# A change to a kernel

A Trainium2 kernel in raw Bass. Each change is traced through the code before it is run; then its result is given, and at the end why.

## The inputs

From the reference program:

~~~python
D_MODEL = 1024
BATCH = 1
SEQ = 256
DEPTH = 2
MIX_WIDTH = D_MODEL
GM_HEADS = 4
GM_WIDTH = MIX_WIDTH // 2
GM_HEAD_DIM = GM_WIDTH // GM_HEADS
GM_CHUNK = 128
GLA_HEADS = 4
GLA_WIDTH = MIX_WIDTH - GM_WIDTH
GLA_DV = GLA_WIDTH // GLA_HEADS
GLA_KEY_WIDTH = GLA_WIDTH // 2
GLA_DK = GLA_KEY_WIDTH // GLA_HEADS
GLA_GATE_RANK = 16
GLA_TAU = 16.0
GLA_CHUNK = 64
IN_COLS = 2 * GM_WIDTH + 2 * GLA_KEY_WIDTH + 2 * GLA_WIDTH + GLA_GATE_RANK
D_FF = 2816
N_EXPERTS = 8
TOP_K = 2
D_FF_EXPERT = 3584
N_DENSE = (DEPTH + 1) // 2
N_MOE = DEPTH // 2
LN_EPS = 1e-5
RMS_EPS = 1e-6
DEEPNORM_ALPHA = (2 * DEPTH) ** 0.25
DEEPNORM_BETA = (8 * DEPTH) ** -0.25
GRID_W = 64
HEAD_DIM = 64
A_HEADS = 8
A_KV_HEADS = 2
B_HEADS = 8
B_KV_HEADS = 2
C_HEADS = D_MODEL // HEAD_DIM
Q_BLOCK = 128
WINDOW = 128
NA_KH = 8
NA_KW = 16
MEM_TOKENS = 256
MEM_HEADS = 4
MEM_HEAD_DIM = D_MODEL // MEM_HEADS
D_FF_2 = 256 * ((8 * D_MODEL // 3 + 255) // 256)
ROPE_THETA = 10000.0
N_ODD = DEPTH // 2
def setup_inputs(seed=0):
    out = dict(first_inputs(seed))
    for name, value in second_inputs(seed + 1).items():
        if name != "x":
            out[name + "_2"] = value
    return out
def setup_inputs(seed=0):
    import zlib
    import numpy as np
    out = dict(_drawn_inputs(seed))
    spreads = {}
    factors = {'gm_ln_b': 8.0,
     'gla_ba': 4.957,
     'ab_q_gain_2': 8.0,
     'ab_k_gain_2': 8.0,
     'ab_sink_2': 8.0,
     'c_rpb_2': 8.0}
    for name, (base, spread) in spreads.items():
        noise = np.random.default_rng([zlib.crc32(name.encode()), seed]).standard_normal(out[name].shape)
        drawn = base * np.exp(spread * noise) if base else spread * noise
        out[name] = __import__('jax').numpy.asarray(drawn.astype(out[name].dtype))
    for name, factor in factors.items():
        out[name] = (out[name] * factor).astype(out[name].dtype)
    return out
~~~

## The kernel

This version passes the check below. Parts that the changes do not touch are left out, as marked.

~~~python
import numpy as np
import concourse.bass as bass
from concourse import mybir
P = 128
F32 = mybir.dt.float32
F32R = mybir.dt.float32r
ALU = mybir.AluOpType
ACT = mybir.ActivationFunctionType
AX = mybir.AxisListType
T = 256
TT = T // P
D = 1024
# ... lines 13 to 24 left out
HD = 64
# ... lines 26 to 38 left out
AHEAD = 4
CONST = {}
def build_constants():
    cols = []
    def add(name, a):
        a = np.asarray(a, np.float32).reshape(P, -1)
        start = sum(c.shape[1] for c in cols)
        CONST[name] = (start, a.shape[1])
        cols.append(a)
    eye = np.eye(P, dtype=np.float32)
    add("identity", eye)
# ... lines 50 to 65 left out
    e = np.arange(N_EXP)
    add("earlier_expert", np.tile((e[None, :] < e[:, None]).astype(np.float32).reshape(1, -1), (P, 1)))
    return np.concatenate(cols, axis=1)
CONST_ARRAY = build_constants()
class Steps:
    def __init__(self, nc, name, counted, by=1):
        self.sem = nc.alloc_semaphore(name)
        self.known = counted.get(name, {})
        self.made = {}
        self.value = 0
        self.by = by
    def step(self, *keys):
        self.value += self.by
        for key in keys:
            assert key not in self.made, key
            self.made[key] = self.value
        return self.sem, self.by
    def same(self, key, made):
        self.made[key] = self.made[made]
    def at(self, *key):
        if self.known:
            return self.sem, self.known[key]
        return self.sem, 1
class Queue:
    def __init__(self, eng):
        self.eng = eng
        self.passed = {}
    def wait_ge(self, sem, value):
        if self.passed.get(sem, 0) < value:
            self.passed[sem] = value
            self.eng.wait_ge(sem, value)
class Program:
    def __init__(self, nc, a, out, counted):
        self.nc, self.a, self.out = nc, a, out
        self.pe, self.act, self.dve = Queue(nc.tensor), Queue(nc.scalar), Queue(nc.vector)
        self.pool, self.sp = Queue(nc.gpsimd), Queue(nc.sync)
        self.all_steps = {}
        self.counted = counted
        self.t = self.steps("tensor_results")
        self.rounded = self.steps("weights_rounded")
        self.s = self.steps("scalar_results")
        self.split = self.steps("weights_split")
        self.v = self.steps("vector_results")
        self.g = self.steps("gpsimd_results")
        self.landed = [self.steps(f"slot{i}_landed", 16) for i in range(RING)]
        self.x_landed = self.steps("x_landed", 16)
        self.const_landed = self.steps("consts_landed", 16)
        self.rows_landed = self.steps("param_rows_landed", 16)
        self.small_landed = {st: self.steps(f"small_landed{st}", 16) for st in (0, 2, 3, 6, 9, 10)}
        self.norm_g_landed = self.steps("norm_gain_landed", 16)
        self.gain_landed = self.steps("gains_landed", 16)
        self.stored = self.steps("stores", 16)
        self.place_memory()
        self.plan_slots()
    def steps(self, name, by=1):
        self.all_steps[name] = made = Steps(self.nc, name, self.counted, by)
        return made
    def place_memory(self):
        nc = self.nc
        base = (nc.sbuf_base + 31) // 32 * 32
        at = [base]
        def put(name, shape, dt=F32):
            words = int(np.prod(shape[1:]))
            offset = at[0]
            at[0] += (words * 4 + 31) // 32 * 32
            return nc.alloc_sbuf_tensor_at(name, shape, dt, offset=offset)
        def over(name, shape, dt, offset):
            return nc.alloc_sbuf_tensor_at(name, shape, dt, offset=offset)
        x_at = at[0]
        self.x_hi = put("x_hi", [P, KT, T], F32R)
        self.x_lo = put("x_lo", [P, KT, T], F32R)
        self.rows = put("x_rows", [P, TT, D])
        gain_at = at[0]
        self.gain = put("gain_bias", [P, 2, D])
        self.consts = put("consts", [P, CONST_ARRAY.shape[1]])
        self.params = put("param_rows", [P, P])
        self.cols = put("param_cols", [P, P])
        self.pickT = put("pickT", [P, TT, P], F32R)
        self.stats = put("stats", [P, TT, 2, 6])
        self.mv = put("mean_var", [P, TT, 2])
        self.rstd = put("rstd", [P, TT])
        self.minus_half = put("minus_half", [P, 32])
        small_at = at[0]
        self.small = put("small", [P, 512])
        self.place = put("slot_of_token", [P, TT, N_EXP])
        self.chosen = put("chosen", [P, TT, N_EXP])
        self.slot_gate = put("slot_gate", [P, 1])
        self.overflow = put("overflow", [P, 1], mybir.dt.int32)
        self.biggest = put("largest_count", [P, 1])
        self.sink = put("sink", [P, 8])
        self.gains = put("gains", [P, 2, HD])
# ... lines 157 to 239 left out
    def const(self, name):
        start, n = CONST[name]
        return self.consts[:, start:start + n]
    def plan_slots(self):
# ... lines 244 to 255 left out
        self.ring = Ring(self, self.landed, self.rounded, self.split)
        self.first_loads = {}
        for st, stage in enumerate(self.stages):
# ... lines 259 to 284 left out
        self.ring.place([st for st, stage in enumerate(self.stages) if stage[0] in ("gla", "ab", "c", "mem")])
    def plan_attention(self, st, blocks, wo, last_head):
        n = 2 * len(blocks)
        self.ring.square_blocks(st, [(w, c, kh) for w, c in blocks + [(wo, 0), (wo, 512)] for kh in range(2)])
# ... lines 289 to 295 left out
class Ring:
    def __init__(self, p, landed, rounded, split):
        self.p, self.landed, self.rounded, self.split = p, landed, rounded, split
        self.names, self.load, self.frees = [], {}, []
        self.slot, self.before = {}, {}
# ... lines 301 to 303 left out
    def square_blocks(self, st, blocks):
        for n, (w, col, kh) in enumerate(blocks):
            src = w[kh * 512:(kh + 1) * 512, col:col + 512].rearrange("(k p) n -> p k n", p=P)
            self.add((st, n), [("whole", src)])
# ... lines 308 to 312 left out
    def down(self, st, q, w_down, row):
        self.add((st, "down", q), [("rows", w_down[row:row + FC, 0:D].rearrange("(j p) n -> p j n", p=P))])
# ... lines 315 to 323 left out
        for k, (q, tt) in enumerate(order):
# ... lines 325 to 344 left out
    def place(self, mixers, slots=range(RING)):
# ... lines 346 to 348 left out
        for name in self.names:
            while True:
# ... lines 351 to 356 left out
                if holder is None:
                    free.append((self.slot[what], ("used", what)))
                else:
                    free.append((what, holder))
            self.slot[name], self.before[name] = free.pop(0)
        for what, holder in coming:
            assert holder is not None or what in self.slot
    def fetch(self, *names):
        p = self.p
        for name in names:
            i = self.slot[name]
            raw = p.raw[i]
            if self.before[name] is not None:
                p.sp.wait_ge(*p.t.at(*self.before[name]))
            views = {
                "whole": raw[:, :].rearrange("p (k n) -> p k n", k=4),
                "gate": raw[:, :].rearrange("p (k m n) -> p k m n", k=4, m=2)[:, :, 0, :],
                "up": raw[:, :].rearrange("p (k m n) -> p k m n", k=4, m=2)[:, :, 1, :],
                "rows": raw[:, :].rearrange("p (j n) -> p j n", j=2),
            }
            for view, src in self.load[name]:
                p.nc.sync.dma_start(views[view], src).then_inc(*self.landed[i].step((name, view)))
    def round(self, *names):
        p = self.p
        for name in names:
            i = self.slot[name]
            p.act.wait_ge(*self.landed[i].at(name, self.load[name][-1][0]))
            p.nc.scalar.activation(p.part_hi[i][:, :], p.raw[i][:, :], ACT.Copy).then_inc(*self.rounded.step((name,)))
    def subtract(self, *names):
        p = self.p
        for name in names:
            i = self.slot[name]
# ... lines 389 to 391 left out
    def ready(self, name):
        self.p.pe.wait_ge(*self.split.at(name))
        i = self.slot[name]
# ... lines 395 to 399 left out
def pe_turn_block(p, src, bank, *key):
    nc = p.nc
    for k in range(4):
        mm = nc.tensor.transpose(p.bank[bank][:, k * P:(k + 1) * P], src[:, k * P:(k + 1) * P], p.const("identity"))
    mm.then_inc(*p.t.step(key))
def pe_turn_rows(p, st, tt):
    p.pe.wait_ge(*p.v.at("rows", st, tt))
    for half in range(2):
        pe_turn_block(p, p.rows[:, tt, half * 512:(half + 1) * 512], 2 * tt + half, "rows_turned", st, 2 * tt + half)
# ... lines 409 to 415 left out
def pe_rows_block(p, st, n, tt, bank, hi, lo, name, x=False, between=None):
    pe = p.pe
    for kh in range(2):
        slot = (st, n + kh)
        w_hi, w_lo = p.ring.ready(slot)
        if x:
            pe.wait_ge(*p.v.at("x", st, 2 * tt + kh))
        mm = pe_four(p, p.bank[bank][:, :], hi, lo, kh, tt, w_hi, w_lo, kh == 0, kh == 1)
        if kh == 0:
            if tt == 1:
                mm.then_inc(*p.t.step(("used", slot)))
            if between is not None:
                between()
    if tt == 1:
        mm.then_inc(*p.t.step((name, st, n, tt), ("used", slot)))
    else:
        mm.then_inc(*p.t.step((name, st, n, tt)))
def pe_transposed(p, st, n, banks, hi, lo, name):
    for kh in range(2):
        slot = (st, n + kh)
        w_hi, w_lo = p.ring.ready(slot)
        for b in range(2):
            for m in (2 * b, 2 * b + 1):
                for k in range(4):
                    kk = kh * 4 + k
                    w = slice(k * 512 + m * P, k * 512 + (m + 1) * P)
                    mm = product(p.nc, p.bank[banks[b]][:, (m % 2) * T:(m % 2 + 1) * T], w_hi[:, w], w_lo[:, w],
                                 hi[:, kk, :], lo[:, kk, :], start=(kk == 0 and m % 2 == 0), stop=(kk == KT - 1))
        if kh == 0:
            mm.then_inc(*p.t.step(("used", slot)))
        else:
            mm.then_inc(*p.t.step((name, st, n), ("used", slot)))
def pe_out_part(p, st, n, tt, half, kh, hi, lo):
    slot = (st, n)
    w_hi, w_lo = p.ring.ready(slot)
    mm = pe_four(p, p.bank[2 * tt + half][:, :], hi, lo, kh, tt, w_hi, w_lo, kh == 0, kh == 1)
    made = []
    if tt == 1:
        made.append(("used", slot))
    if kh == 1:
        made.append(("acc", st, tt, half))
    if made:
        mm.then_inc(*p.t.step(*made))
def pe_out_projection(p, st, n, hi, lo):
    following = p.stages[st + 1][0]
    for tt in range(TT):
        for half in range(2):
            for kh in range(2):
                if tt == 1 and half == 1 and kh == 1 and following != "mem":
                    pe_turn_rows(p, st, 0)
                pe_out_part(p, st, n + 2 * half + kh, tt, half, kh, hi, lo)
        if tt == 0 and following == "mem":
# ... lines 468 to 479 stand in the diff
    mm.then_inc(*p.t.step(("columns",)))
    p.pe.wait_ge(*p.v.at("columns"))
def pe_ffn_up(p, st, k, q, tt, kh):
    slot = (st, "up", q, kh)
    w_hi, w_lo = p.ring.ready(slot)
    p.pe.wait_ge(*p.v.at("x", st, 2 * tt + kh))
    mm = pe_four(p, p.bank[4 + k % 2][:, :], p.x_hi, p.x_lo, kh, tt, w_hi, w_lo, kh == 0, kh == 1)
    made = []
    if kh == 1:
        made.append(("up", st, k))
    if tt == 1:
        made.append(("used", slot))
    if made:
        mm.then_inc(*p.t.step(*made))
def pe_ffn_turn(p, st, k):
    pe = p.pe
    pe.wait_ge(*p.v.at("h", st, k))
    if k >= 2:
        pe.wait_ge(*p.v.at("hT", st, k - 2))
    for j in range(2):
        mm = p.nc.tensor.transpose(p.bank[6 + k % 2][:, j * P:(j + 1) * P], p.h[k % 2][:, j * P:(j + 1) * P], p.const("identity"))
    mm.then_inc(*p.t.step(("h_turned", st, k)))
def pe_ffn_down(p, st, k, q, tt):
    slot = (st, "down", q)
    w_hi, w_lo = p.ring.ready(slot)
    p.pe.wait_ge(*p.v.at("hT", st, k))
    for j in range(2):
        for half in range(2):
            cols = slice(j * D + half * 512, j * D + (half + 1) * 512)
            mm = product(p.nc, p.bank[2 * tt + half][:, :], p.hT_hi[k % 2][:, j, :], p.hT_lo[k % 2][:, j, :],
                         w_hi[:, cols], w_lo[:, cols], start=(q == 0 and j == 0), stop=(q == NFF - 1 and j == 1))
    made = [("down", st, k)]
    if q == NFF - 1:
        made += [("acc", st, tt, 0), ("acc", st, tt, 1)]
    if tt == 1:
        made.append(("used", slot))
    mm.then_inc(*p.t.step(*made))
def pe_ffn(p, st):
    order = ffn_order()
    for k, (q, tt) in enumerate(order):
        if k >= 2:
            p.pe.wait_ge(*p.v.at("h", st, k - 2))
        pe_ffn_up(p, st, k, q, tt, 0)
        if k:
            pe_ffn_turn(p, st, k - 1)
        if k == 1 and st:
            pe_turn_rows(p, st - 1, 1)
        pe_ffn_up(p, st, k, q, tt, 1)
        if k:
            pe_ffn_down(p, st, k - 1, *order[k - 1])
    k = len(order) - 1
    pe_ffn_turn(p, st, k)
    if st + 1 < len(p.stages):
        pe_turn_rows(p, st, 0)
    pe_ffn_down(p, st, k, *order[k])
def pe_gla(p, st, layer):
    pe, nc, g = p.pe, p.nc, p.gla
# ... lines 537 to 542 stand in the diff
    pe_rows_block(p, st, 2, 1, 7, p.x_hi, p.x_lo, "vg")
    pe.wait_ge(*p.v.at("a_parts", st))
    for k in range(KT):
        mm = product(nc, p.bank[2][0:GLA_RANK, 0:T], g["a_hi"][:, k, :], g["a_lo"][:, k, :],
                     p.x_hi[:, k, :], p.x_lo[:, k, :], start=(k == 0), stop=(k == KT - 1))
    mm.then_inc(*p.t.step(("a_low_rank", st)))
    if st == 0:
        pe_columns(p)
    pe.wait_ge(*p.v.at("a_low_rank", st))
    pe.wait_ge(*p.small_landed[st].at("gm_b"))
    for dt in range(2):
        mm = nc.tensor.matmul(p.bank[3][:, dt * T:(dt + 1) * T], g["wa2"][:, dt * P:(dt + 1) * P], p.small[0:GLA_RANK, 0:T],
                              start=True, stop=True, skip_group_check=True)
    mm.then_inc(*p.t.step(("z", st)))
    pe_transposed(p, st, 4, [0, 1], p.x_hi, p.x_lo, "qk")
    for tt in range(TT):
        pe.wait_ge(*p.s.at(("u", "vg")[tt], st, 0))
        pe_rows_block(p, st, 6, tt, 4 + tt, p.x_hi, p.x_lo, "v")
    pe.wait_ge(*p.v.at("k_for_chunk", st))
    for jt in range(TT):
        for dt in range(2):
            out = p.bank[2 * jt + dt][:, :].rearrange("p (h i) -> p h i", h=2)
            for c in range(2 * jt, NCH):
                i = slice(c * GLA_CHUNK, (c + 1) * GLA_CHUNK)
                mm = nc.tensor.matmul(out[:, :, i], g["k_for_chunk"][:, c, dt, jt * P:(jt + 1) * P], g["q_heads"][:, dt, :, i],
                                      start=True, stop=True, skip_group_check=True)
    mm.then_inc(*p.t.step(("scores", st)))
    pe.wait_ge(*p.g.at("ws_masked", st))
    pe.wait_ge(*p.s.at("u", st, 1))
    for h in range(GM_HEADS):
        mm = nc.tensor.transpose(p.bank[6][:, h * P:(h + 1) * P], g["ws"][:, h, :], p.const("identity"))
    mm.then_inc(*p.t.step(("ws_turned", st)))
    def gating():
        pe.wait_ge(*p.s.at("wsT", st))
        pe.wait_ge(*p.g.at("v_normed", st, 1))
        for tt in range(TT):
            for h in range(GM_HEADS):
                mm = nc.tensor.matmul(p.bank[tt][:, h * P:(h + 1) * P], g["wsT"][:, h, :],
                                      g["vg"][:, tt, h * P:(h + 1) * P], start=True, stop=True, skip_group_check=True)
        mm.then_inc(*p.t.step(("gating", st)))
    def turn_cat(half, banks):
        for tt in range(TT):
            pe.wait_ge(*p.v.at("cat", st, half, tt))
            src = g["silu_g"] if half else g["u"]
            pe_turn_block(p, src[:, tt, :], banks[tt], "cat_turned", st, half, tt)
    pe.wait_ge(*p.s.at("vg", st, 1))
    pe_rows_block(p, st, 8, 0, 7, p.x_hi, p.x_lo, "g")
    pe.wait_ge(*p.s.at("v", st, 1))
    pe.wait_ge(*p.g.at("scores_masked", st, 1))
    for tt in range(TT):
# ... lines 593 to 599 left out
    pe_rows_block(p, st, 8, 1, 6, p.x_hi, p.x_lo, "g")
# ... lines 601 to 629 left out
def pe_turn_p(p, st, i, prob):
# ... lines 631 to 635 left out
    for qt in range(TT):
        for kt in range(TT):
            mm = nc.tensor.transpose(p.bank[b][:, kt * T + qt * P:kt * T + (qt + 1) * P],
                                     prob[i % 3][:, qt, kt * P:(kt + 1) * P], p.const("identity"))
    mm.then_inc(*p.t.step(("p_turned", st, i)))
def pe_weigh(p, st, i, hd, pT, after):
    pe, nc = p.pe, p.nc
    b, rows, parts = hd["out"]
# ... lines 644 to 646 left out
    for j in range(parts):
        for kt in range(TT):
            mm = nc.tensor.matmul(p.bank[b][rows, j * T:(j + 1) * T], hd["v"](kt, j), pT[i % 2][:, kt, :],
# ... lines 650 to 666 left out
def pe_turn_heads(p, st, kind, tile, b):
    pe, nc = p.pe, p.nc
    for tt in range(TT):
        pe.wait_ge(*p.v.at("rotated", st, kind, tt))
    for tt in range(TT):
        mm = nc.tensor.transpose(p.bank[b][:, tt * P:(tt + 1) * P],
                                 p.ab["rot"][:, tt, 2 * tile:2 * tile + 2, :].rearrange("p h d -> p (h d)"),
                                 p.const("identity"))
    mm.then_inc(*p.t.step(("heads_turned", st, kind, tile)))
def pe_ab(p, st):
# ... lines 677 to 679 left out
    pe_rows_block(p, st, 0, 0, 4, p.x_hi, p.x_lo, "proj", x=True)
    pe_rows_block(p, st, 2, 0, 5, p.x_hi, p.x_lo, "proj", between=second_rows)
    pe_rows_block(p, st, 0, 1, 6, p.x_hi, p.x_lo, "proj", x=True)
    pe_rows_block(p, st, 2, 1, 7, p.x_hi, p.x_lo, "proj")
    pe_rows_block(p, st, 4, 0, 0, p.x_hi, p.x_lo, "proj")
    pe_rows_block(p, st, 4, 1, 1, p.x_hi, p.x_lo, "proj")
# ... lines 686 to 701 left out
def pe_c(p, st):
# ... lines 703 to 705 left out
    pe_rows_block(p, st, 0, 0, 4, p.x_hi, p.x_lo, "v_att", x=True)
    pe_rows_block(p, st, 2, 0, 5, p.x_hi, p.x_lo, "v_att", between=second_rows)
    pe_rows_block(p, st, 0, 1, 6, p.x_hi, p.x_lo, "v_att", x=True)
    pe_rows_block(p, st, 2, 1, 7, p.x_hi, p.x_lo, "v_att")
    pe_transposed(p, st, 4, [0, 1], p.x_hi, p.x_lo, "qT")
    pe_transposed(p, st, 6, [2, 3], p.x_hi, p.x_lo, "qT")
    pe.wait_ge(*p.s.at("v_att", st, 1, 0))
    pe_transposed(p, st, 8, [4, 5], p.x_hi, p.x_lo, "kT")
    pe.wait_ge(*p.s.at("v_att", st, 1, 1))
    pe_transposed(p, st, 10, [6, 7], p.x_hi, p.x_lo, "kT")
    pe_attention(p, st, c_heads(p, st), [g["p0"], g["p1"], g["p2"]], [g["pT0"], g["pT1"]], {})
    pe_out_projection(p, st, 12, g["cat_hi"], g["cat_lo"])
def pe_mem(p, st):
# ... lines 719 to 723 left out
    for tt in range(TT):
        pe.wait_ge(*p.s.at("kT", st, 0, tt))
        pe_rows_block(p, st, 4, tt, 4 + tt, p.mem_hi, p.mem_lo, "v_att")
    pe_turn_rows(p, st - 1, 1)
    for tt in range(TT):
        pe.wait_ge(*p.s.at("kT", st, 1, tt))
        pe_rows_block(p, st, 6, tt, 6 + tt, p.mem_hi, p.mem_lo, "v_att")
    for n in range(4):
        pe.wait_ge(*p.v.at("x", st, n))
    for half in range(2):
        pe_transposed(p, st, 8 + 2 * half, [2 * half, 2 * half + 1], p.x_hi, p.x_lo, "qT")
    pe_attention(p, st, mem_heads(p, st), [g["p0"], g["p1"], g["p2"]], [g["pT0"], g["pT1"]], {})
    pe_out_projection(p, st, 12, g["cat_hi"], g["cat_lo"])
def pe_router(p, st):
# ... lines 738 to 742 left out
    for k in range(KT):
        mm = product(nc, p.bank[4][0:E, 0:T], p.router_hi[:, k, :], p.router_lo[:, k, :],
                     p.x_hi[:, k, :], p.x_lo[:, k, :], start=(k == 0), stop=(k == KT - 1))
    mm.then_inc(*p.t.step(("router",)))
    pe.wait_ge(*p.v.at("logitT"))
    for tt in range(TT):
        mm = nc.tensor.transpose(p.bank[5][:, tt * P:(tt + 1) * P], p.logitT[:, tt * P:(tt + 1) * P], p.const("identity"))
# ... lines 750 to 767 left out
        for tt in range(TT):
# ... lines 769 to 775 left out
    for tt in range(TT):
# ... lines 777 to 779 left out
def pe_expert_up(p, st, q):
# ... lines 781 to 785 left out
    for kh in range(2):
        slot = (st, "up", q, kh)
        w_hi, w_lo = p.ring.ready(slot)
# ... lines 789 to 793 left out
        if kh == 0:
            mm.then_inc(*p.t.step(("used", slot)))
    mm.then_inc(*p.t.step(("up", q), ("used", slot)))
def pe_expert_turn(p, q):
# ... lines 798 to 806 left out
    for j in range(2):
        mm = nc.tensor.transpose(p.bank[bank][:, j * P:(j + 1) * P], p.h[q % 2][:, j * P:(j + 1) * P], p.const("identity"))
    mm.then_inc(*p.t.step(("h_turned", q)))
def pe_expert_down(p, st, q):
    pe, nc = p.pe, p.nc
    slot, par = (st, "down", q), q % 2
    e, first = q // 14, q % 14 == 0
    w_hi, w_lo = p.ring.ready(slot)
# ... lines 815 to 822 left out
    mm.then_inc(*p.t.step(("down", q), ("used", slot)))
def pe_turn_pick(p, e):
# ... lines 825 to 827 left out
    for tt in range(TT):
        mm = nc.tensor.transpose(p.bank[7][:, tt * P:(tt + 1) * P], p.pick[:, tt, 0:P].bitcast(F32), p.const("identity"))
# ... lines 830 to 833 left out
    for tt in range(TT):
# ... lines 835 to 861 left out
def act_x(p, st, tt):
    for half in range(2):
        n = 2 * tt + half
        p.act.wait_ge(*p.t.at("rows_turned", st - 1, n))
        act_high_and(p, p.x_hi[:, half * 4:half * 4 + 4, tt * P:(tt + 1) * P],
                     p.bank[n][:, :].rearrange("p (k t) -> p k t", k=4), "x_hi", st, n)
def act_ahead(p, st, i, j):
    p.ring.round(*p.first_loads[st][i:j])
# ... lines 870 to 882 left out
def act_ffn(p, st):
# ... lines 884 to 886 left out
    for k, (q, tt) in enumerate(order):
# ... lines 888 to 891 left out
        early, late = dense_splits(p, st, k)
        p.ring.round(*early)
# ... lines 894 to 902 left out
def act_gla(p, st, layer):
# ... lines 904 to 913 left out
        for tt in range(TT):
# ... lines 915 to 942 left out
    for tt in range(TT):
# ... lines 944 to 960 left out
    for tt in range(TT):
# ... lines 962 to 968 left out
    act_ahead(p, st + 1, 0, 2)
    act_x(p, st + 1, 0)
    act_ahead(p, st + 1, 2, 4)
# ... lines 972 to 1004 left out
def act_out_projection(p, st):
    act_ahead(p, st + 1, 0, 2)
    if p.stages[st + 1][0] == "mem":
# ... lines 1008 to 1012 left out
        act_ahead(p, st + 1, 2, 4)
    else:
        act_ahead(p, st + 1, 2, 3)
        act_x(p, st + 1, 0)
        act_ahead(p, st + 1, 3, 4)
# ... lines 1018 to 1091 left out
    for tt in range(TT):
# ... lines 1093 to 1095 left out
    for tt in range(TT):
# ... lines 1097 to 1105 left out
def act_router(p, st):
# ... lines 1107 to 1113 left out
    for n in range(4):
        cols = slice(n % 2 * 512, (n % 2 + 1) * 512)
        act_high_and(p, p.n_hi[:, n // 2, cols], p.rows[:, n // 2, cols], "n_hi", n)
    alpha = p.stages[st][5]
    for n in range(4):
        x = p.rows[:, n // 2, n % 2 * 512:(n % 2 + 1) * 512]
# ... lines 1120 to 1129 left out
def act_experts(p, st, last=True):
# ... lines 1131 to 1147 left out
    for e in range(N_EXP):
# ... lines 1149 to 1155 left out
        if last and e + 1 == N_EXP:
            act_ahead(p, st + 1, 0, 1)
# ... lines 1158 to 1166 left out
def dve_x(p, st, tt):
    for half in range(2):
        n = 2 * tt + half
        at = slice(half * 4, half * 4 + 4), slice(tt * P, (tt + 1) * P)
        p.dve.wait_ge(*p.s.at("x_hi", st, n))
        dve_low(p, p.x_lo[:, at[0], at[1]], p.bank[n][:, :].rearrange("p (k t) -> p k t", k=4), p.x_hi[:, at[0], at[1]], "x", st, n)
def dve_ahead(p, st, i, j):
    p.ring.subtract(*p.first_loads[st][i:j])
def dve_sum(p, st, tt):
    dve, nc = p.dve, p.nc
    eps, alpha = p.stages[st][4:6]
    for half in range(2):
        x = p.rows[:, tt, half * 512:(half + 1) * 512]
# ... lines 1180 to 1183 left out
    for half in range(2):
# ... lines 1185 to 1188 left out
        made = nc.vector.bn_stats(p.stats[:, tt, half, :], p.rows[:, tt, half * 512:(half + 1) * 512])
# ... lines 1190 to 1195 left out
def dve_norm(p, st, tt):
    dve, nc = p.dve, p.nc
    x = p.rows[:, tt, :]
# ... lines 1199 to 1203 left out
    nc.vector.scalar_tensor_tensor(out=x, in0=x, scalar=p.rstd[:, tt:tt + 1], in1=p.gain[:, 1, :],
                                   op0=ALU.mult, op1=ALU.add).then_inc(*p.v.step(("rows", st, tt)))
# ... lines 1206 to 1208 left out
def dve_ffn(p, st):
# ... lines 1210 to 1213 left out
    for k, (q, tt) in enumerate(order):
# ... lines 1215 to 1219 left out
        early, late = dense_splits(p, st, k)
        p.ring.subtract(*early)
        if k == last - 1:
            dve_sum(p, st, 0)
        dve.wait_ge(*p.s.at("hT_hi", st, k))
        dve_low(p, p.hT_lo[k % 2][:, :, :], p.bank[6 + k % 2][:, 0:FC].rearrange("p (j t) -> p j t", j=2),
                p.hT_hi[k % 2][:, :, :], "hT", st, k)
        if k == 0 and st:
            dve_x(p, st, 1)
        if k == last - 1:
            dve_norm(p, st, 0)
        if k == last and not final:
            dve_x(p, st + 1, 0)
        p.ring.subtract(*late)
    dve_rows(p, st, 1)
def dve_gla(p, st, layer):
    dve, nc, g = p.dve, p.nc, p.gla
    slots = p.first_loads[st]
    vst = p.vstats
    rs = p.inv[:, 0:8].rearrange("p (t h) -> p t h", t=TT)
    log_a, tmp, b_cum, exp_b = g["log_a"], g["tmp_a"], g["b_cum"], g["exp_b"]
    if st:
        dve_x(p, st, 1)
    dve.wait_ge(*p.s.at("a_hi", st))
    dve_low(p, g["a_lo"][:, :, :], g["a_raw"][:, :, :], g["a_hi"][:, :, :], "a_parts", st)
    p.ring.subtract(slots[4], slots[5])
    dve.wait_ge(*p.t.at("a_low_rank", st))
    nc.vector.tensor_copy(p.small[0:GLA_RANK, 0:T], p.bank[2][0:GLA_RANK, 0:T]).then_inc(*p.v.step(("a_low_rank", st)))
    if st == 0:
        dve.wait_ge(*p.t.at("columns"))
        nc.vector.tensor_copy(p.cols[:, :], p.bank[3][:, 0:P]).then_inc(*p.v.step(("columns",)))
        dve.wait_ge(*p.v.at("columns"))
    dve.wait_ge(*p.t.at("z", st))
    for dt in range(2):
        c = 8 + 2 * layer + dt
        made = nc.vector.tensor_scalar(log_a[:, dt, :], p.bank[3][:, dt * T:(dt + 1) * T], p.cols[:, c:c + 1], None, ALU.add)
    made.then_inc(*p.v.step(("z", st)))
    dve.wait_ge(*p.s.at("abs_z", st))
    nc.vector.tensor_scalar(log_a[:, :, :], log_a[:, :, :], 0.0, None, ALU.min).then_inc(*p.v.step(("z_min", st)))
    dve.wait_ge(*p.s.at("ln_z", st))
    dve.wait_ge(*p.v.at("z_min", st))
# ... lines 1261 to 1266 stand in the diff
    span = p.spans
    dve.wait_ge(*p.v.at("b_cum", st))
    nc.vector.tensor_copy(span[:, :, 0:1], tot[:, :, 0:1])
    nc.vector.tensor_copy(span[:, :, 2:3], tot[:, :, 1:2])
    nc.vector.tensor_copy(span[:, :, 5:6], tot[:, :, 2:3]).then_inc(*p.v.step(("spans_1", st)))
    dve.wait_ge(*p.v.at("spans_1", st))
    nc.vector.tensor_tensor(span[:, :, 1:2], span[:, :, 0:1], tot[:, :, 1:2], ALU.add)
    nc.vector.tensor_tensor(span[:, :, 4:5], span[:, :, 2:3], tot[:, :, 2:3], ALU.add).then_inc(*p.v.step(("spans_2", st)))
    dve.wait_ge(*p.v.at("spans_2", st))
    nc.vector.tensor_tensor(span[:, :, 3:4], span[:, :, 1:2], tot[:, :, 2:3], ALU.add).then_inc(*p.v.step(("spans", st)))
    p.ring.subtract(slots[6])
    dve.wait_ge(*p.s.at("vg", st, 1))
    for tt in range(TT):
        for h in range(GM_HEADS):
            made = nc.vector.bn_stats(vst[:, tt, h, 0:6], g["vg"][:, tt, h * P:(h + 1) * P])
    made.then_inc(*p.v.step(("v_stats", st)))
    dve.wait_ge(*p.v.at("v_stats", st))
    for tt in range(TT):
        for h in range(GM_HEADS):
            made = nc.vector.bn_aggr(vst[:, tt, h, 6:8], vst[:, tt, h, 0:6])
    made.then_inc(*p.v.step(("v_mean_var", st)))
    dve.wait_ge(*p.v.at("v_mean_var", st))
    nc.vector.tensor_scalar(rs, vst[:, :, :, 7], LN_EPS, None, ALU.add).then_inc(*p.v.step(("v_eps_added", st)))
    dve.wait_ge(*p.s.at("exp_b", st))
    dve.wait_ge(*p.t.at("qk", st, 4))
    dve.wait_ge(*p.g.at("q_zero", st))
    for dt in range(2):
        for hh in range(2):
            part = slice(hh * HD, (hh + 1) * HD)
            nc.vector.scalar_tensor_tensor(
                out=g["q_heads"][part, dt, hh, :], in0=p.bank[0][part, dt * T:(dt + 1) * T],
                scalar=GLA_DK ** -0.5, in1=exp_b[part, dt, :], op0=ALU.mult, op1=ALU.mult)
    dve.wait_ge(*p.s.at("exp_minus_b", st))
    nc.vector.tensor_tensor(g["k_inv"][:, :, :], p.bank[1][:, :].rearrange("p (d t) -> p d t", d=2), tmp[:, :, :],
                            ALU.mult).then_inc(*p.v.step(("k_inv", st)))
    p.ring.subtract(slots[7])
    kc = g["k_for_chunk"]
    dve.wait_ge(*p.v.at("k_inv", st))
    dve.wait_ge(*p.g.at("k_zero", st))
    dve.wait_ge(*p.s.at("exp_spans", st))
    for c in range(NCH):
# ... lines 1308 to 1318 left out
    for tt in range(TT):
# ... lines 1320 to 1326 left out
    for tt in range(TT):
# ... lines 1328 to 1333 left out
        for tt in range(TT):
# ... lines 1335 to 1346 left out
        for tt in range(TT):
# ... lines 1348 to 1362 left out
def dve_out_projection(p, st):
    dve_ahead(p, st + 1, 0, 2)
    if p.stages[st + 1][0] == "mem":
# ... lines 1366 to 1372 left out
        dve_ahead(p, st + 1, 2, 4)
    else:
        dve_rows(p, st, 0)
        dve_ahead(p, st + 1, 2, 3)
        dve_x(p, st + 1, 0)
        dve_ahead(p, st + 1, 3, 4)
    dve_rows(p, st, 1)
def dve_attention(p, st, heads, scale, prob, cat_hi, cat_lo, meanwhile):
    dve, nc = p.dve, p.nc
    n = len(heads)
    for i in range(n + 4):
        if i < n:
# ... lines 1385 to 1392 left out
            else:
# ... lines 1394 to 1397 left out
                for qt in range(TT):
                    bias = hd["bias"](qt)
                    rows = lambda ap: ap.rearrange("p (m w) -> p m w", w=bias.shape[2])
                    made = nc.vector.scalar_tensor_tensor(
                        out=rows(P_[:, qt, :]), in0=rows(p.bank[b][:, qt * T:(qt + 1) * T]), scalar=scale,
# ... lines 1403 to 1516 left out
def dve_router(p, st):
# ... lines 1518 to 1538 left out
    for tt in range(TT):
# ... lines 1540 to 1567 left out
    for tt in range(TT):
# ... lines 1569 to 1575 left out
    for n in range(4):
        tt, half = divmod(n, 2)
        cols = slice(half * 512, (half + 1) * 512)
        dve.wait_ge(*p.s.at("n_hi", n))
        dve_low(p, p.n_lo[:, tt, cols], p.rows[:, tt, cols], p.n_hi[:, tt, cols], "n_lo", n)
# ... lines 1581 to 1598 left out
    for tt in range(TT):
# ... lines 1600 to 1611 left out
def dve_experts(p, st, last=True):
    dve, nc = p.dve, p.nc
    def chunk(q, after=None):
# ... lines 1615 to 1631 left out
    def add(e):
        for tt in range(TT):
            for half in range(2):
                part = p.rows[:, tt, half * 512:(half + 1) * 512]
# ... lines 1636 to 1643 left out
    for e in range(N_EXP):
# ... lines 1645 to 1648 left out
        if last and e + 1 == N_EXP:
            dve_ahead(p, st + 1, 0, 1)
# ... lines 1651 to 1657 left out
def pool_load(p, landed, name, dst, src):
    p.nc.gpsimd.dma_start(dst, src).then_inc(*landed.step((name,)))
# ... lines 1660 to 1670 left out
def pool_gain(p, st):
    pool, (gain, bias) = p.pool, p.stages[st][2:4]
    if st:
        pool.wait_ge(*p.v.at("rows", st - 1, 1))
# ... lines 1675 to 1703 left out
    for tt in range(TT):
        nc.gpsimd.tensor_tensor(g["vg"][:, tt, :], g["vg"][:, tt, :], g["gm_g"][:, :], ALU.mult).then_inc(
            *p.g.step(("v_gained", st, tt)))
        pool.wait_ge(*p.g.at("v_gained", st, tt))
        nc.gpsimd.tensor_tensor(g["vg"][:, tt, :], g["vg"][:, tt, :], g["gm_b"][:, :], ALU.add).then_inc(
            *p.g.step(("v_normed", st, tt)))
    for jt in range(TT):
        sT = g["scoresT"][:, jt, :, jt * P:(jt + 1) * P]
        pool.wait_ge(*p.s.at("scores", st, jt, 1))
        nc.gpsimd.affine_select(out=sT, in_=sT, compare_op=ALU.is_ge, fill=0.0, base=0,
                                pattern=[[0, GLA_HEADS], [1, P]], channel_multiplier=-1).then_inc(
            *p.g.step(("scores_masked", st, jt)))
    pool.wait_ge(*p.t.at("ws_turned", st))
    pool_load(p, p.norm_g_landed, st, g["norm_g"][:, :], a["gla_norm_g"][layer].partition_broadcast(P))
    pool.wait_ge(*p.norm_g_landed.at(st))
    for tt in range(TT):
        if tt:
            pool.wait_ge(*p.v.at("o_mean_square", st))
            pool_power(p, p.inv[:, 0:8], p.minus_half[:, 0:8], "o_rstd", st)
        pool.wait_ge(*p.s.at("silu_g", st, tt))
        nc.gpsimd.tensor_tensor(g["silu_g"][:, tt, :], g["silu_g"][:, tt, :], g["norm_g"][:, :], ALU.mult).then_inc(
            *p.g.step(("gate_gained", st, tt)))
def pool_router(p, st):
    pool, nc = p.pool, p.nc
    pool.wait_ge(*p.t.at("cat_turned", st - 1, 1, 1))
    pool_load(p, p.small_landed[st], "router", p.router_raw[:, :, :], p.a["router_w"][0].rearrange("(k p) e -> p k e", p=P))
    nc.gpsimd.memset(p.logitT[:, :], 0.0).then_inc(*p.g.step(("logitT_zero",)))
    nc.gpsimd.memset(p.before_me[:, :, :], 1.0).then_inc(*p.g.step(("before_me_ones",)))
    pool.wait_ge(*p.g.at("before_me_ones"))
    strict = p.before_me[:, 0, :]
    nc.gpsimd.affine_select(out=strict, in_=strict, compare_op=ALU.is_gt, fill=0.0, base=0, pattern=[[1, P]],
                            channel_multiplier=-1).then_inc(*p.g.step(("before_me",)))
def pool_ab(p, st):
    pool, nc = p.pool, p.nc
    def rotate(kind, tt):
        cos, sin, x1, x2, (s0, s1, s2) = ab_rotation(p, kind, tt)
        if kind:
            pool.wait_ge(*p.s.at("proj", st, 2, tt))
            pool.wait_ge(*p.v.at("rotated", st, 0, tt))
        else:
            pool.wait_ge(*p.v.at("rms_gained", st, tt))
        nc.gpsimd.tensor_tensor(s2, x2, cos, ALU.mult).then_inc(*p.g.step(("x2_cos", st, kind, tt)))
# ... lines 1746 to 1751 stand in the diff
        rotate(0, tt)
    for tt in range(TT):
        rotate(1, tt)
def pool_c(p, st):
    pool, nc, bias = p.pool, p.nc, p.qkv["bias"]
    rpb = p.a["c_rpb_2"]
    n_dr, n_dc = 2 * NA_KH - 1, 2 * NA_KW - 1
    for ro in range(2):
        for h in range(C_HEADS):
            off = h * n_dr * n_dc + (NA_KH - 1 - 2 - ro) * n_dc + NA_KW - GRID_W
            src = bass.AP(rpb.tensor, off, [[1, GRID_W], [n_dc, BIAS_ROWS], [1, GRID_W]])
            pool_load(p, p.small_landed[st], ("bias", ro, h), bias[ro * GRID_W:(ro + 1) * GRID_W, h, :, :], src)
    pool.wait_ge(*p.small_landed[st].at(("bias", 1, C_HEADS - 1)))
    for h in range(C_HEADS):
        nc.gpsimd.tensor_tensor(bias[:, h, :, :], bias[:, h, :, :],
                                p.const("neighbours").unsqueeze(1).to_broadcast([P, BIAS_ROWS, GRID_W]), ALU.add).then_inc(
            *p.g.step(("bias", st, h)))
def pool_mem(p, st):
    last = MIX_LAST[p.stages[st - 1][0]]
    p.pool.wait_ge(*p.t.at("weighed", st - 1, last))
    pool_load(p, p.small_landed[st], "mem", p.mem_row[:, :, :], p.a["mem_2"][0].rearrange("(t p) d -> p t d", p=P))
MIX_LAST = {"ab": 15, "c": 15, "mem": 3}
def ab_heads(p, st):
    g = p.ab
    window = p.const("window").rearrange("p (q k) -> p q k", q=TT)
    heads = []
    for kind in range(2):
        for h in range(8):
            rows = slice((h % 2) * HD, (h % 2 + 1) * HD)
            kv, tile = h // 4, kind * 4 + h // 2
            at = kind * 768 + 640 + kv * HD
            heads.append(dict(
                terms=[(g["qT"][rows, tile, :], g["kT"][rows, kind * 2 + kv, :])],
                v=lambda kt, j, at=at: g["proj"][:, kt, at:at + HD],
                bias=(lambda qt: window[:, qt, :].unsqueeze(1)) if kind else None, bias_ready=None,
                sink=p.sink[:, h:h + 1] if kind else None,
                out=(tile % 2, rows, 1), flush=(tile, 1) if h % 2 else None,
                ready=[("heads_turned", st, kind, 3 if kind else 5)]))
    return heads
def c_heads(p, st):
    g = p.qkv
    heads = []
    for h in range(C_HEADS):
        rows = slice((h % 2) * HD, (h % 2 + 1) * HD)
        heads.append(dict(
            terms=[(g["qT"][rows, h // 2, :], g["kT"][rows, h // 2, :])],
            v=lambda kt, j, h=h: g["v_att"][:, kt, h * HD:(h + 1) * HD],
            bias=lambda qt, h=h: g["bias"][:, h, 2 - 2 * qt:2 - 2 * qt + ROWS, ::-1],
            bias_ready=("bias", st, h), sink=None, out=((h // 2) % 2, rows, 1),
# ... lines 1801 to 1812 left out
    for st in stages:
        kind, which = p.stages[st][:2]
# ... lines 1815 to 1825 left out
    for st in stages:
        kind, which = p.stages[st][:2]
# ... lines 1828 to 1838 left out
    for st in stages:
        kind, which = p.stages[st][:2]
# ... lines 1841 to 1851 left out
    for st in stages:
        kind, which = p.stages[st][:2]
# ... lines 1854 to 1870 left out
def sync_store(p, st):
    sp, nc = p.sp, p.nc
    for tt in range(TT):
        sp.wait_ge(*p.v.at("rows", st, tt))
        for half in range(2):
            cols = slice(half * 512, (half + 1) * 512)
            nc.sync.dma_start(p.out[0, tt * P:(tt + 1) * P, cols], p.rows[:, tt, cols]).then_inc(*p.stored.step((tt, half)))
    sp.wait_ge(*p.stored.at(1, 1))
def experts_again(p, st):
# ... lines 1880 to 1887 left out
    t, s, v = (p.steps(f"{n}_results_again") for n in ("tensor", "scalar", "vector"))
    again = Ring(p, [p.steps(f"slot{i}_landed_again", 16) for i in range(RING)], p.steps("weights_rounded_again"),
                 p.steps("weights_split_again"))
    again.expert_chunks(st)
    again.place([])
    back = Ring(p, [p.steps(f"slot{i}_landed_back", 16) for i in range(RING)], p.steps("weights_rounded_back"),
                p.steps("weights_split_back"))
    for name in names[:RING]:
        back.load[name], back.slot[name], back.before[name] = p.ring.load[name], p.ring.slot[name], None
    with nc.If(more > 0):
        for q in queues:
            q.wait_ge(*p.v.at("placed"))
            q.wait_ge(*p.s.at("total", 3))
            q.wait_ge(*p.ring.split.at(names[AHEAD - 1]))
            for name in names[:RING]:
                q.wait_ge(*p.landed[p.ring.slot[name]].at(name, p.ring.load[name][-1][0]))
        p.t, p.s, p.v, p.ring = t, s, v, again
        nc.vector.tensor_scalar(p.place[:, :, :], p.place[:, :, :], float(P), None, ALU.subtract).then_inc(*p.v.step(("moved",)))
        p.dve.wait_ge(*p.v.at("moved"))
        again.fetch(*again.names)
        again.round(*names[:AHEAD])
        again.subtract(*names[:AHEAD])
        pe_experts(p, st)
        act_experts(p, st, last=False)
        dve_experts(p, st, last=False)
        for q in queues:
            q.wait_ge(*p.v.at("added", N_EXP - 1, 1, 1))
        nc.vector.tensor_scalar(p.place[:, :, :], p.place[:, :, :], float(P), None, ALU.add).then_inc(*p.v.step(("moved_back",)))
        back.fetch(*names[:RING])
        back.round(*names[:AHEAD])
        back.subtract(*names[:AHEAD])
        for q in queues:
            q.wait_ge(*p.v.at("moved_back"))
            q.wait_ge(*back.split.at(names[AHEAD - 1]))
            for name in names[:RING]:
                q.wait_ge(*back.landed[back.slot[name]].at(name, back.load[name][-1][0]))
    p.t, p.s, p.v, p.ring = kept
    for q, was in zip(queues, passed):
        q.passed = was
def build_program(nc, args, out, counted):
    p = Program(nc, args, out, counted)
# ... lines 1929 to 1951 stand in the diff
    experts_again(p, moe)
    p.ring.fetch(*p.ring.names[early:])
    sync_store(p, len(p.stages) - 1)
    pe_experts(p, moe)
    pe_turn_rows(p, moe, 0)
    tensor_program(p, behind)
    act_experts(p, moe)
    act_ahead(p, moe + 1, 1, 2)
    act_x(p, moe + 1, 0)
    act_ahead(p, moe + 1, 2, AHEAD)
    scalar_program(p, behind)
    dve_experts(p, moe)
    dve_rows(p, moe, 0)
    dve_ahead(p, moe + 1, 1, 2)
    dve_x(p, moe + 1, 0)
    dve_ahead(p, moe + 1, 2, 3)
    dve_rows(p, moe, 1)
    dve_ahead(p, moe + 1, 3, AHEAD)
    vector_program(p, behind)
    pool_gain(p, moe)
    pool_rstd(p, moe, 0)
    pool_rstd(p, moe, 1)
    pool_gain(p, moe + 1)
    gpsimd_program(p, behind)
    return {name: made.made for name, made in p.all_steps.items()}
_INS = ["x", "w_in", "gm_ws", "gm_bs", "gm_ln_g", "gm_ln_b", "gla_wa2", "gla_ba", "gla_norm_g", "w_out", "ln_mix_g",
        "ln_mix_b", "ffn_w_gate", "ffn_w_up", "ffn_w_down", "router_w", "exp_w_gate", "exp_w_up", "exp_w_down",
        "ln_ffn_g", "ln_ffn_b", "mem_2", "ln_g_2", "ln_b_2", "ffn_w_gate_2", "ffn_w_up_2", "ffn_w_down_2",
        "ab_w_in_2", "ab_w_out_2", "ab_q_gain_2", "ab_k_gain_2", "ab_sink_2", "c_w_in_2", "c_w_out_2", "c_rpb_2",
        "mem_w_q_2", "mem_w_kv_2", "mem_w_o_2"]
def kernel(**inputs):
    import concourse.bacc as _bacc
    from concourse.bass_utils import run_bass_kernel_spmd as _run
    arrays = {}
    for name in _INS + ["consts"]:
        if name == "consts":
            a = CONST_ARRAY
        elif name == "c_rpb_2":
            a = np.ascontiguousarray(np.asarray(inputs[name])[..., ::-1])
        else:
            a = np.ascontiguousarray(inputs[name])
        arrays[f"in_{name}_dram"] = a
    counted = {}
    for _ in range(2):
        nc = _bacc.Bacc("TRN2", target_bir_lowering=False, num_devices=1)
        args = {}
        for name in _INS + ["consts"]:
            a = arrays[f"in_{name}_dram"]
            args[name] = nc.dram_tensor(f"in_{name}_dram", a.shape, mybir.dt.from_np(a.dtype), kind="ExternalInput").ap()
        out = nc.dram_tensor("out_dram", (1, T, D), F32, kind="ExternalOutput").ap()
        counted = build_program(nc, args, out, counted)
    r = _run(nc, [arrays], core_ids=[0])
    return r.results[0]["out_dram"]
~~~

## The check

Each version is built for the chip and then run in the instruction-level simulator with its race detector on. The run must end, and the outputs must be finite and agree with the reference within bounds. A version can fail by a data race, a semaphore race, a deadlock, NaN or inf, wrong values, a read of memory that it has not written, or a refusal by the build. The simulator fills memory that was never written with NaN and refuses most reads of bytes that still belong to an earlier tile.

## Change 1, to the kernel above

~~~diff
--- before.py
+++ after.py
@@ -468,12 +468,10 @@
             p.pe.wait_ge(*p.small_landed[st + 1].at("mem"))
             for b in range(4):
                 pe_turn_block(p, p.mem_row[:, b // 2, b % 2 * 512:(b % 2 + 1) * 512], 4 + b, "mem_turned", st + 1, b)
-def pe_start(p):
-    pe = p.pe
-    pe.wait_ge(*p.const_landed.at("consts"))
-    pe.wait_ge(*p.x_landed.at("x"))
-    for n in range(4):
-        pe_turn_block(p, p.rows[:, n // 2, n % 2 * 512:(n % 2 + 1) * 512], n, "rows_turned", -1, n)
+def pe_turn_x(p, tt):
+    p.pe.wait_ge(*p.x_landed.at("x", tt))
+    for n in (2 * tt, 2 * tt + 1):
+        pe_turn_block(p, p.rows[:, tt, n % 2 * 512:(n % 2 + 1) * 512], n, "rows_turned", -1, n)
 def pe_columns(p):
     p.pe.wait_ge(*p.rows_landed.at("k_gain"))
     mm = p.nc.tensor.transpose(p.bank[3][:, 0:P], p.params[:, :], p.const("identity"))
@@ -537,6 +535,11 @@
     def second_rows():
         if st:
             pe_turn_rows(p, st - 1, 1)
+        else:
+            pe_turn_x(p, 1)
+    if st == 0:
+        pe.wait_ge(*p.const_landed.at("identity"))
+        pe_turn_x(p, 0)
     pe_rows_block(p, st, 0, 0, 4, p.x_hi, p.x_lo, "u", x=True)
     pe_rows_block(p, st, 2, 0, 5, p.x_hi, p.x_lo, "vg", between=second_rows)
     pe_rows_block(p, st, 0, 1, 6, p.x_hi, p.x_lo, "u", x=True)
@@ -1261,6 +1264,7 @@
     nc.vector.tensor_tensor(log_a[:, :, :], log_a[:, :, :], tmp[:, :, :], ALU.subtract).then_inc(*p.v.step(("log_a", st)))
     flat = lambda t: t[:, :, :].rearrange("p d t -> p (d t)")
     dve.wait_ge(*p.v.at("log_a", st))
+    dve.wait_ge(*p.const_landed.at("consts"))
     nc.vector.tensor_tensor_scan(flat(b_cum), p.const("scan_keep"), flat(log_a), 0.0, ALU.mult, ALU.add).then_inc(
         *p.v.step(("b_cum", st)))
     tot = b_cum[:, :, :].rearrange("p d (c j) -> p d c j", j=GLA_CHUNK)[:, :, :, GLA_CHUNK - 1]
@@ -1746,6 +1750,7 @@
         pool.wait_ge(*p.v.at("x1_cos", st, kind, tt))
         pool.wait_ge(*p.g.at("x2_cos", st, kind, tt))
         nc.gpsimd.tensor_tensor(x1, x1, sin, ALU.mult).then_inc(*p.g.step(("x1_sin", st, kind, tt)))
+    pool.wait_ge(*p.const_landed.at("consts"))
     for tt in range(TT):
         pool.wait_ge(*p.v.at("mean_square", st, tt))
         pool_power(p, p.inv[:, tt * NH:(tt + 1) * NH], p.minus_half[:, 0:NH], "head_rstd", st, tt)
@@ -1929,23 +1934,32 @@
     moe = [st for st, stage in enumerate(p.stages) if stage[0] == "moe"][0]
     before, behind = range(0, moe), range(moe + 1, len(p.stages))
     early = p.ring.names.index(p.first_loads[moe][0]) + RING
-    nc.sync.dma_start(p.rows[:, :, :], args["x"][0].rearrange("(t p) d -> p t d", p=P)).then_inc(*p.x_landed.step(("x",)))
-    nc.sync.dma_start(p.consts[:, :], args["consts"]).then_inc(*p.const_landed.step(("consts",)))
-    p.ring.fetch(*p.ring.names[:early])
-    pe_start(p)
+    names = p.ring.names
+    eye = CONST["identity"][1]
+    x = lambda tt: nc.sync.dma_start(p.rows[:, tt, :], args["x"][0, tt * P:(tt + 1) * P, :]).then_inc(*p.x_landed.step(("x", tt)))
+    x(0)
+    nc.sync.dma_start(p.consts[:, 0:eye], args["consts"][:, 0:eye]).then_inc(*p.const_landed.step(("identity",)))
+    p.ring.fetch(*names[:2])
+    x(1)
+    p.ring.fetch(*names[2:4])
+    nc.sync.dma_start(p.consts[:, eye:], args["consts"][:, eye:]).then_inc(*p.const_landed.step(("consts",)))
+    p.ring.fetch(*names[4:early])
     tensor_program(p, before)
     pe_router(p, moe)
     act_x(p, 0, 0)
+    act_ahead(p, 0, 0, 2)
     act_x(p, 0, 1)
-    act_ahead(p, 0, 0, AHEAD)
+    act_ahead(p, 0, 2, AHEAD)
     scalar_program(p, before)
     act_router(p, moe)
     dve_x(p, 0, 0)
+    dve_ahead(p, 0, 0, 2)
     dve_x(p, 0, 1)
-    dve_ahead(p, 0, 0, AHEAD)
+    dve_ahead(p, 0, 2, AHEAD)
     vector_program(p, before)
     dve_router(p, moe)
     pool_start(p)
+    p.pool.wait_ge(*p.landed[p.ring.slot[names[1]]].at(names[1], "whole"))
     pool_gla_loads(p, 0, 0)
     pool_gain(p, 0)
     gpsimd_program(p, before)
~~~

### Trace

**Step 1. The diff, hunk by hunk.**
- `pe_start` becomes `pe_turn_x(p, tt)`: it waits on `x_landed` at `("x", tt)` and turns two blocks of `rows` into banks 2tt and 2tt+1, under key `("rows_turned", -1, n)`.
- `pe_gla`: at st 0, `second_rows` now calls `pe_turn_x(p, 1)`. A wait on `const_landed` at `identity` and `pe_turn_x(p, 0)` come before the first rows block.
- `dve_gla`: a wait for `consts` before the scan that reads `scan_keep`.
- `pool_ab`: a wait for `consts` before its loop.
- `build_program`: x is loaded as two DMAs and consts as two DMAs, and `fetch` is cut into names[:2], [2:4], [4:early]. ACT and DVE now run x half 0, loads 0..1, x half 1, loads 2..3. Pool waits for names[1] to land before `pool_gla_loads`.

**Step 2. Shapes and bytes of the split loads.**
`p.rows[:, tt, :]` is [128, 1024], and `args["x"][0, tt*P:(tt+1)*P, :]` is [128, 1024]. For tt = 0 that is tokens 0..127, for tt = 1 tokens 128..255, the same placement as the former `(t p) d -> p t d`. The consts halves are columns 0:128 and 128:end. `identity` is added first, so `CONST["identity"]` is (0, 128), and the split covers every column once.

**Step 3. Does each transpose read a landed identity and landed rows?**
PE waits for `identity` and then for `("x", 0)` before turning rows[:, 0]. Half 1 waits for `("x", 1)`. The names exist in `step` calls. Counts: x(0) makes 16, x(1) 32; identity makes 16, consts 32.

Can the wait for 16 be met by the second DMA? x(1) follows x(0) on SP with only the `identity` load and `fetch(*names[:2])` between, and first fetches into unused slots presumably wait for nothing (the placing lines are partly left out). The Trainium skill states that completion is not FIFO per issuing engine, and that two DMAs in flight on one semaphore can fill the first one's count. So `x_landed >= 16` and `const_landed >= 16` do not prove that the first transfer landed. This is a real hazard on the chip. Whether the detector treats two DMAs of one issuing queue as unordered is not shown. It stays open as a possible fault.

**Step 4. Banks.**
Half 0 goes to banks 0 and 1, half 1 to banks 2 and 3; the rows blocks use 4, 5, 6, 7. Bank 2 is next written by `a_low_rank`, after PE's wait for `a_parts`, which DVE issues later than `dve_x(p, 0, 1)` in its program order. PE also waits for `("x", 0, 2)` and `("x", 0, 3)` in the third rows block (`x=True`, tt = 1), and those steps follow DVE's reads of banks 2 and 3, themselves after ACT's `x_hi`. No conflict there.

**Step 5. Can PE reach the second half's turn? PE's order at st 0.**
1. `pe_turn_x(p, 0)` steps `rows_turned` -1, 0 and -1, 1.
2. `pe_rows_block(p, st, 0, 0, 4, ..., x=True)`: kh 0 calls `p.ring.ready((0, 0))` and waits for x 0; kh 1 calls `ready((0, 1))` and waits for x 1.
3. `pe_rows_block(p, st, 2, 0, 5, ..., between=second_rows)`: kh 0 has `slot = (0, 2)`, and `w_hi, w_lo = p.ring.ready(slot)` executes `self.p.pe.wait_ge(*self.split.at(name))`. Only after the four products does `between()` run.

So the turn of half 1 is queued behind a wait for the split of (0, 2).

**Step 6. Who splits (0, 2)?**
ACT's order: `act_x(p, 0, 0)`, `act_ahead(p, 0, 0, 2)`, `act_x(p, 0, 1)`, `act_ahead(p, 0, 2, AHEAD)`. The first call of `act_ahead` rounds `first_loads[0][0:2]`, the second [2:4].

DVE's order: `dve_x(p, 0, 0)`, `dve_ahead(p, 0, 0, 2)`, `dve_x(p, 0, 1)`, `dve_ahead(p, 0, 2, AHEAD)`.

Is entry 2 of `first_loads[0]` the block (0, 2)? The line that fills the list is left out. `square_blocks` enumerates names as `(st, n)` in order, and `dve_gla` subtracts `slots[4], slots[5]` and then 6 and 7 around blocks 4 (qk) and 6 (v), which agrees with entry n being (0, n). So (0, 2) falls in the second `act_ahead`.

**Step 7. Follow the waits.**
- ACT in `act_x(p, 0, 1)`, n = 2: `p.act.wait_ge(*p.t.at("rows_turned", st - 1, n))`, key (-1, 2). That step is made by `pe_turn_x(p, 1)`.
- PE has `pe_turn_x(p, 1)` behind `ready((0, 2))`.
- The split of (0, 2) comes from `dve_ahead(p, 0, 2, AHEAD)`, behind `dve_x(p, 0, 1)`, which waits for `x_hi` 0, 2 from ACT. The rounding it needs sits behind the same ACT wait.

Does PE's in-order stream let the transpose pass the wait? The wait is issued on PE ahead of it, and the skill gives only LDWEIGHTS a pull-ahead, with matmuls in program order. The cycle is PE (split 3) → DVE → ACT → PE (`rows_turned` -1, 2), and nothing outside it steps these counters.

**Step 8. Did the same order exist before?**
Formerly `pe_start` turned all four blocks before any `ready`, so ACT's `act_x(p, 0, 1)` depended on no split. For later stages, ACT rounds entries 0..3 by the end of the stage before, for instance in `act_out_projection` or, in the moe case, after `act_x(st + 1, 0)`, before the second half is needed. Only st 0 has half 1 ahead of entries 2 and 3.

**Step 9. Remaining places.**
`scan_keep` is guarded by the new DVE wait at 32, the full count. In `pool_ab`, `consts` is at 32 as well. The Pool wait on names[1], `"whole"`, is stepped by `fetch(*names[:2])` provided slot 1 holds a square block, and SP issues that without needing Pool. Other early readers of the later constants lie in left-out lines.

**Step 10. Weighing.**
The circular wait holds on every schedule: the first stage would stop after PE's second block of products, and the run would not end. The shared DMA semaphores of step 3 could be flagged first as a semaphore race, but that depends on how same-queue DMAs are treated. The forecast is a deadlock.

Verdict before the run: it deadlocks (chance of passing: 3 in 100).

### Result

The version failed with a semaphore race.

~~~text
SemaphoreRace: PE (I-336) waits for semaphore $116 consts_landed >= 16, which can be met by SP (I-173) (incremented it to 16) and also by SP (I-179) (incremented it to 32): on hardware the wait may pass after either.
~~~

## Trying a fix

Step 3 left this open: I-173 is the `identity` load, I-179 the `consts` load, and I-336 waits on their shared `consts_landed`. `x_landed` has the same slip. Each load needs its own semaphore; the cycle of steps 5 to 7 also needs entry 2 split before half 1.

~~~diff
--- before.py
+++ after.py
@@ -109,5 +109,6 @@
         self.g = self.steps("gpsimd_results")
         self.landed = [self.steps(f"slot{i}_landed", 16) for i in range(RING)]
-        self.x_landed = self.steps("x_landed", 16)
+        self.x_landed = [self.steps(f"x{tt}_landed", 16) for tt in range(TT)]
+        self.identity_landed = self.steps("identity_landed", 16)
         self.const_landed = self.steps("consts_landed", 16)
         self.rows_landed = self.steps("param_rows_landed", 16)
@@ -470,5 +471,5 @@
                 pe_turn_block(p, p.mem_row[:, b // 2, b % 2 * 512:(b % 2 + 1) * 512], 4 + b, "mem_turned", st + 1, b)
 def pe_turn_x(p, tt):
-    p.pe.wait_ge(*p.x_landed.at("x", tt))
+    p.pe.wait_ge(*p.x_landed[tt].at("x", tt))
     for n in (2 * tt, 2 * tt + 1):
         pe_turn_block(p, p.rows[:, tt, n % 2 * 512:(n % 2 + 1) * 512], n, "rows_turned", -1, n)
@@ -539,5 +540,5 @@
             pe_turn_x(p, 1)
     if st == 0:
-        pe.wait_ge(*p.const_landed.at("identity"))
+        pe.wait_ge(*p.identity_landed.at("identity"))
         pe_turn_x(p, 0)
     pe_rows_block(p, st, 0, 0, 4, p.x_hi, p.x_lo, "u", x=True)
@@ -1937,7 +1938,7 @@
     names = p.ring.names
     eye = CONST["identity"][1]
-    x = lambda tt: nc.sync.dma_start(p.rows[:, tt, :], args["x"][0, tt * P:(tt + 1) * P, :]).then_inc(*p.x_landed.step(("x", tt)))
+    x = lambda tt: nc.sync.dma_start(p.rows[:, tt, :], args["x"][0, tt * P:(tt + 1) * P, :]).then_inc(*p.x_landed[tt].step(("x", tt)))
     x(0)
-    nc.sync.dma_start(p.consts[:, 0:eye], args["consts"][:, 0:eye]).then_inc(*p.const_landed.step(("identity",)))
+    nc.sync.dma_start(p.consts[:, 0:eye], args["consts"][:, 0:eye]).then_inc(*p.identity_landed.step(("identity",)))
     p.ring.fetch(*names[:2])
     x(1)
@@ -1948,13 +1949,13 @@
     pe_router(p, moe)
     act_x(p, 0, 0)
-    act_ahead(p, 0, 0, 2)
+    act_ahead(p, 0, 0, 3)
     act_x(p, 0, 1)
-    act_ahead(p, 0, 2, AHEAD)
+    act_ahead(p, 0, 3, AHEAD)
     scalar_program(p, before)
     act_router(p, moe)
     dve_x(p, 0, 0)
-    dve_ahead(p, 0, 0, 2)
+    dve_ahead(p, 0, 0, 3)
     dve_x(p, 0, 1)
-    dve_ahead(p, 0, 2, AHEAD)
+    dve_ahead(p, 0, 3, AHEAD)
     vector_program(p, before)
     dve_router(p, moe)
~~~

Each wait for 16 now counts one DMA alone, so no later load can meet it. With entries 0 to 2 split before half 1, PE passes `ready((0, 2))` and reaches `pe_turn_x(p, 1)`, which breaks the cycle. Two more semaphores are allocated, likely within the 256 on the core, of which some are reserved. The main risk is a left-out reader of later constants that relied on PE's former wait for all of `consts`. A pass is expected. Chance of passing: 80 in 100.

The patched version passed the check.

The run confirms that the patched version builds, ends and agrees with the reference; it was not run on a chip. The split order rests on a left-out line filling `first_loads`. The patch cures the race. On ACT and DVE, half 1's preparation now queues behind entry 2. No message showed the race on `x_landed`; it rests on `fetch(*names[:2])` waiting for nothing, which left-out lines of `place` decide. "Each load needs its own semaphore" was too strict: had SP waited for the first load's 16 before it issued the second, a shared semaphore would be safe too. "Each wait for 16" holds for the patched semaphores; slots' are reused.

## Why change 1 failed

The deciding rule is in the Trainium skill's DMA page: completion is not FIFO per issuing engine, and a later DMA's early engine completions can fill an earlier one's count. Among DMA increments, as here, an uncounted one is safe only if ordered after the wait or after the counted increments; here it was neither. Formerly each semaphore had one DMA, so 16 was its final count. A chip could turn `rows` with a partly landed `identity`.

The trace in hindsight. Step 3 found the pair, the counts 16 and 32 and the page's rule, then left it open with "Whether the detector treats two DMAs of one issuing queue as unordered is not shown". Step 10 ranked it behind the deadlock on that doubt. The check lists a semaphore race as a failure, and the page says that nothing orders DMAs across the 16 DMA engines, over which a load is spread, so no queue order could excuse the wait. The printed order also spoke for the race being met first: `const_landed.at("identity")` is PE's first wait in the printed part of `pe_gla` at st 0, ahead of any `ready((0, 2))`.

The circular wait of steps 5 to 7 follows from the printed order, given that `first_loads[0][2]` is block (0, 2), but no run showed it: the race ended the first run. The patched version does not have it, on the same condition: `act_ahead(p, 0, 0, 3)` and `dve_ahead(p, 0, 0, 3)` put the split of that block ahead of ACT's and DVE's work on half 1.

To carry over. When several DMAs step one semaphore, as after a split, check every wait for less than the final count. If a later DMA is ordered neither after that wait nor after the increments that the wait counts, its engine increments can help satisfy the wait, even from the same queue.
